# A change to a kernel

A Trainium2 kernel in raw Bass. Each change is traced through the code before it is run; then its result is given, and at the end why.

## The inputs

From the reference program:

~~~python
D_MODEL = 1024
BATCH = 1
SEQ = 512
DEPTH = 1
MIX_WIDTH = D_MODEL
ATTN_WIDTH = D_MODEL // 2
GDN_WIDTH = MIX_WIDTH - ATTN_WIDTH
DIFF_HEAD_DIM = 128
DIFF_QK_DIM = DIFF_HEAD_DIM // 2
DIFF_HEADS = ATTN_WIDTH // DIFF_HEAD_DIM
ATTN_BLOCK = 128
GDN_HEAD_DIM = 128
GDN_HEADS = GDN_WIDTH // GDN_HEAD_DIM
CONV_WIDTH = 4
GDN_CHUNK = 64
IN_COLS = 3 * ATTN_WIDTH + 4 * GDN_WIDTH + 2 * GDN_HEADS
N_KEYS = 128
N_EXPERTS = N_KEYS * N_KEYS
PEER_HEADS = 8
PEER_TOPK = 16
PEER_KEY_DIM = 256
PEER_HALF = PEER_KEY_DIM // 2
PEER_BLOCK = 128
MOD_CHUNKS = 6
NORM_EPS = 1e-6
NEG_INF = -1e30
kernel_name = "hymba_diffattn_gdn_peer_layer"
_drawn_inputs = setup_inputs
def setup_inputs(seed: int = 0) -> dict:
    key = jax.random.key(seed)
    ks = jax.random.split(key, 24)
    D = D_MODEL
    def nrm(k, shape, scale):
        return jax.random.normal(k, shape, jnp.float32) * scale
    dt = jnp.exp(jax.random.uniform(ks[10], (DEPTH, GDN_HEADS), jnp.float32,
                                    minval=math.log(1e-3), maxval=math.log(1e-1)))
    return {
        "x": nrm(ks[0], (BATCH, SEQ, D), 1.0),
        "c": nrm(ks[1], (BATCH, D), 1.0),
        "w_mod": nrm(ks[2], (DEPTH, D, MOD_CHUNKS * D), 0.5 * D ** -0.5),
        "b_mod": nrm(ks[3], (DEPTH, MOD_CHUNKS * D), 0.01),
        "pre_mix_gain": 1.0 + nrm(ks[4], (DEPTH, D), 0.02),
        "post_mix_gain": 1.0 + nrm(ks[5], (DEPTH, D), 0.02),
        "pre_ffn_gain": 1.0 + nrm(ks[6], (DEPTH, D), 0.02),
        "post_ffn_gain": 1.0 + nrm(ks[7], (DEPTH, D), 0.02),
        "w_in": nrm(ks[8], (DEPTH, D, IN_COLS), D ** -0.5),
        "conv_w": nrm(ks[9], (DEPTH, CONV_WIDTH, 3 * GDN_WIDTH), CONV_WIDTH ** -0.5),
        "a_log": jnp.log(jax.random.uniform(ks[11], (DEPTH, GDN_HEADS), jnp.float32,
                                             minval=1.0, maxval=16.0)),
        "dt_bias": dt + jnp.log(-jnp.expm1(-dt)),
        "lambda_q1": nrm(ks[12], (DEPTH, DIFF_QK_DIM), 0.1),
        "lambda_k1": nrm(ks[13], (DEPTH, DIFF_QK_DIM), 0.1),
        "lambda_q2": nrm(ks[14], (DEPTH, DIFF_QK_DIM), 0.1),
        "lambda_k2": nrm(ks[15], (DEPTH, DIFF_QK_DIM), 0.1),
        "attn_norm_gain": 1.0 + nrm(ks[16], (DEPTH, DIFF_HEAD_DIM), 0.02),
        "gdn_norm_gain": 1.0 + nrm(ks[17], (DEPTH, GDN_HEAD_DIM), 0.02),
        "w_out": nrm(ks[18], (DEPTH, MIX_WIDTH, D), MIX_WIDTH ** -0.5),
        "w_query": nrm(ks[19], (DEPTH, D, PEER_HEADS * PEER_KEY_DIM), D ** -0.5),
        "sub_keys": nrm(ks[20], (DEPTH, PEER_HEADS, 2, N_KEYS, PEER_HALF), PEER_HALF ** -0.5),
        "expert_down": nrm(ks[21], (DEPTH, N_EXPERTS, D), D ** -0.5),
        "expert_up": nrm(ks[22], (DEPTH, N_EXPERTS, D), D ** -0.5),
    }
def setup_inputs(seed=0):
    import zlib
    import numpy as np
    out = dict(_drawn_inputs(seed))
    spreads = {}
    factors = {'post_ffn_gain': 8.0, 'lambda_q2': 4.591, 'gdn_norm_gain': 3.018}
    for name, (base, spread) in spreads.items():
        noise = np.random.default_rng([zlib.crc32(name.encode()), seed]).standard_normal(out[name].shape)
        drawn = base * np.exp(spread * noise) if base else spread * noise
        out[name] = __import__('jax').numpy.asarray(drawn.astype(out[name].dtype))
    for name, factor in factors.items():
        out[name] = (out[name] * factor).astype(out[name].dtype)
    return out
~~~

## The kernel

This version passes the check below. Parts that the changes do not touch are left out, as marked.

~~~python
import math
from contextlib import ExitStack
import concourse.bass as bass
from concourse import mybir
F32 = mybir.dt.float32
F32R = mybir.dt.float32r
BF16 = mybir.dt.bfloat16
I32 = mybir.dt.int32
U32 = mybir.dt.uint32
ALU = mybir.AluOpType
ACT = mybir.ActivationFunctionType
AX_X = mybir.AxisListType.X
P = 128
D = 1024
SEQ = 512
KD = D // P
NB = SEQ // P
H = 4
HD = 128
QK = 64
CH = 128
NCH = SEQ // CH
CJ = 64
EPS = 1e-6
# ... lines 25 to 30 left out
T_VA, T_Z, T_KQ, T_GDN, T_OUT, T_QUERY = 0, 4, 8, 16, 28, 36
SLOT0 = T_KQ + 2
N_MOD = 48
T_DOWN = 52
T_UP = T_DOWN + N_TILES
T_ALL = T_UP + N_TILES
RAW = 4
SPLIT = 2
AHEAD = RAW + 2
WSLOT = 4
BEST = [9 + 24 * b for b in range(NB)]
NG = NB - 1
TD = NG * P
ROWS = 8
PICKS = PH * TOPK
APICK = 8
# ... lines 47 to 53 stand in the diff
WARM = 10
FINISH = (3, 0, 1, 2)
def mod_order(m):
    half, r = divmod(m, 24)
    return (3 * half + r % 2, r // 2) if r < 16 else (3 * half + 2, r - 16)
def build(nc, x, c, mod_tiles, mod_bias_col, gain_cols, in_tiles,
# ... lines 60 to 65 left out
    with ExitStack() as ctx:
# ... lines 67 to 77 left out
        ident = at("ident", [P, P], F32)
# ... lines 79 to 89 left out
        whi = at("whi", [P, SPLIT, D], F32R)
        wlo = at("wlo", [P, SPLIT, D], F32R)
        acts = cursor[0]
        act_hi = at("act_hi", [P, KD, SEQ], F32R)
        act_lo = at("act_lo", [P, KD, SEQ], F32R)
# ... lines 95 to 102 left out
        onat = at("onat", [P, NB, D], F32, cursor[0] - 4 * D * 4)
# ... lines 104 to 116 left out
        TT = at("TT", [P, NB, 512], F32)
# ... lines 118 to 125 left out
        vbeta = at("vbeta", [P, NB, 512], F32, after_t)
# ... lines 127 to 139 left out
        xij = at("xij", [P, 2, P], I32, after_t)
        LT = at("LT", [P, NB, 512], F32, acts)
        LM = at("LM", [P, NB, 512], F32)
        QKT = at("QKT", [P, NB, 512], F32)
        wT = at("wT", [P, NB, 512], F32)
# ... lines 145 to 150 stand in the diff
            return masks[:, m, :].unsqueeze(1).to_broadcast([P, H, P])
        def by_head(ap):
            return ap.rearrange("p (h n) -> p h n", h=H)
        conv_w = mrow[:, 0:48].rearrange("p (n j) -> p n j", n=12)
        hgain = mrow[:, 48:50]
# ... lines 156 to 165 left out
        VK_STEPS = (9, 11, 13, 15)
# ... lines 167 to 173 left out
        o_ms = gsm[:, 176:208]
        def heads(g0):
            return o_ms.rearrange("p (b g) -> p b g", b=NB)[:, :, g0:g0 + 4]
        alog4 = gsm[:, 208:212]
        dt4 = gsm[:, 212:216]
        bank = [ctx.enter_context(nc.psum_tensor(f"bank{i}", [P, 512], F32)) for i in range(8)]
        cursor[0] = phase
        S = at("S", [P, NB, 2 * PH, P], F32)
# ... lines 182 to 282 left out
        s_oa = sem("attn_out_copied")
# ... lines 284 to 290 left out
        s_tc = sem("inv_T_transpose_copied")
# ... lines 292 to 309 left out
        s_osq = sem("gdn_head_squares")
        s_asq = sem("attn_head_squares_then_roots")
        s_ams = sem("attn_mean_squares_then_inverse_roots")
        s_ona = sem("attn_heads_normed")
# ... lines 314 to 316 left out
        s_qkv = sem("scan_outputs")
        s_st = sem("scan_state")
        s_oc = sem("scan_out_copied")
        s_oms = sem("head_mean_squares")
        s_omr = sem("head_roots")
        s_on = sem("heads_normed")
        s_oT = sem("o_transposed")
        s_ohi = sem("o_hi")
        s_olo = sem("o_lo")
# ... lines 326 to 353 left out
        s_yb = sem("y_block_done")
# ... lines 355 to 370 left out
        def _(sp):
# ... lines 372 to 423 left out
            sp.wait_ge(s_on, NB)
# ... lines 425 to 438 left out
            def down_tiles(t0, count):
                with sp.Fori(0, count // 4) as i:
                    for j in range(4):
# ... lines 442 to 445 left out
                        slot = (T_DOWN + AHEAD + j) % RAW
                        dq(raw[:, slot, :], expert_tiles[t + AHEAD]).then_inc(s_raw[slot], 16)
# ... lines 448 to 464 left out
            def up_tile(t, j, raw_more, gates_more):
                slot = (T_UP + AHEAD + j) % RAW
                if raw_more:
                    sp.wait_ge(s_lo, t + (T_UP + AHEAD - RAW + 1))
                    dq(raw[:, slot, :], expert_tiles[t + (N_TILES + AHEAD)]).then_inc(s_raw[slot], 16)
# ... lines 470 to 493 left out
        def _(pool):
            g = nc.gpsimd
            g.memset(ident[:], 0.0)
            g.memset(ones[:], 1.0)
            g.memset(small[:, 0:1], EPS)
# ... lines 499 to 509 left out
            g.affine_select(out=ident[:], in_=ident[:], compare_op=ALU.not_equal, fill=1.0, base=0,
                            pattern=[[-1, P]], channel_multiplier=1).then_inc(s_pool, 1)
            def lo(n, j):
                pool.wait_ge(s_hi, n + 1)
                g.tensor_tensor(wlo[:, j % SPLIT, :], raw[:, j % RAW, :],
                                whi[:, j % SPLIT, :].bitcast(F32), ALU.subtract).then_inc(s_lo, 1)
            def lows(t0, t1):
                with pool.Fori(0, (t1 - t0) // RAW) as i:
                    for j in range(RAW):
                        lo(i * RAW + (t0 + j), t0 + j)
            def by_head(ap):
                return ap.rearrange("p (h n) -> p h n", h=H)
            pool.wait_ge(s_lo, T_KQ)
            lows(T_KQ, T_OUT)
            pool.wait_ge(s_sc, H * NB)
            g.memset(zeros[:], 0.0).then_inc(s_zm, 1)
            pool.wait_ge(s_kg, 2 * NB)
            for t in range(NB):
# ... lines 528 to 546 stand in the diff
                g.tensor_tensor(xn[:, b, :], xn[:, b, :], xs2[:, b, :], ALU.add).then_inc(s_x1[b], 1)
            lows(T_QUERY, T_DOWN)
            for n in range(T_DOWN, T_DOWN + 2):
                pool.wait_ge(s_hi, n + 1)
                g.tensor_tensor(wlo4[:, n % WSLOT, :], raw[:, n % RAW, :],
                                whi4[:, n % WSLOT, :].bitcast(F32), ALU.subtract).then_inc(s_lo, 1)
            act_cells = act_dram.rearrange("n p s -> (n p s)").unsqueeze(1)
            expert_rows = expert_tiles.rearrange("n p d -> (n p) d")
            gate_cells = gate_flat.unsqueeze(1)
# ... lines 556 to 592 left out
        def _(act):
            sc = nc.scalar
            def hi(n):
# ... lines 596 to 601 left out
                sc.copy(whi[:, n % SPLIT, :], raw[:, n % RAW, :]).then_inc(s_hi, 1)
# ... lines 603 to 605 left out
            sc.activation(rx[:, 0:1], eps_t, ACT.Sqrt)
            act.wait_ge(s_x, 16 * NB)
            for b in range(2):
                sc.activation(qkvT[:, 0:2, :], xn[:, b, :].rearrange("p (a n) -> p a n", a=2),
                              ACT.Square, accum_out=ssq[:, b:b + 1]).then_inc(s_ssq, 1)
                act.wait_ge(s_ssq, b + 1)
            act.wait_ge(s_xsd, 2)
            sc.activation(rstd, ssq, ACT.Sqrt, scale=1.0 / D, bias=eps_t).then_inc(s_rt, 1)
# ... lines 614 to 620 left out
            def h_made(k):
# ... lines 622 to 628 left out
                sc.activation(wk[:, k % 4, :], bank[k][:] if k < 2 else qkvT[:, k, :], ACT.Identity,
                              bias=bcol[:, 0, k:k + 1], scale=acol[:, 0, k:k + 1]).then_inc(s_hf, 1)
                act.wait_ge(s_hf, k + 1)
                sc.copy(act_hi[:, k, :], wk[:, k % 4, :]).then_inc(s_hhi, 1)
# ... lines 633 to 652 left out
            def shifted(half, buf):
                for k in range(KD + 1):
                    if k < KD and k % 2 == 0:
# ... lines 656 to 659 left out
                        sc.activation(buf[:, k % 4, :], bank[4 + k % 4][:], ACT.Identity,
                                      bias=bcol[:, half, k:k + 1],
                                      scale=acol[:, half, k:k + 1]).then_inc(s_hf, 1)
                    if k >= 1:
# ... lines 664 to 667 left out
                        sc.copy(act_hi[:, k - 1, :], buf[:, (k - 1) % 4, :]).then_inc(s_hhi, 1)
# ... lines 669 to 676 left out
            def kq_copy(n):
                act.wait_ge(s_used, n + 1)
                h = (n - T_KQ) // 2
                dst, scale = (qaT, QK ** -0.5) if (n - T_KQ) % 2 else (kaT, 1.0)
                sc.mul(dst[:, h, :], bank[n % 2][:], scale).then_inc(s_kq, 1)
# ... lines 682 to 693 left out
            def exps(i):
                act.wait_ge(s_mx, i + 1)
                n = (i % NB + 1) * P
                for m in range(2):
                    last = sc.activation(pr[:, i % 2, m, 0:n], pr[:, i % 2, m, 0:n], ACT.Exp,
                                         bias=asm[:, i % 2, 2 + m:3 + m],
                                         accum_out=asm[:, i % 2, 4 + m:5 + m])
# ... lines 701 to 707 left out
            for s in range(T_OUT - SLOT0):
# ... lines 709 to 715 left out
                if s in (10, 14):
# ... lines 717 to 723 left out
                    for n in range(4 * g, 4 * g + 4):
                        sc.activation(l2r[:, n, :], qkvT[:, n, :], ACT.Square).then_inc(s_sq, 1)
# ... lines 726 to 729 left out
            def inverse_norm(n):
                act.wait_ge(s_l2r, n + 1)
                r = l2r[:, L2_ORDER[n], :]
                sc.activation(r, r, ACT.Exp, scale=-0.5).then_inc(s_l2e, 1)
            for n in range(4):
                inverse_norm(n)
            for t in range(NB):
                act.wait_ge(s_du[0], t + 1)
                sc.activation(LM[:, t, :], LM[:, t, :], ACT.Exp, scale=-1.0).then_inc(s_de, 1)
# ... lines 739 to 749 left out
            for t in range(NB):
                act.wait_ge(s_LT, t + 1)
                sc.copy(LT[:, t, :], bank[t][:]).then_inc(s_LTc, 1)
                act.wait_ge(s_t1, t + 1)
                sc.copy(TT[:, t, :], bank[4 + t][:]).then_inc(s_td, 1)
            act.wait_ge(s_conv, 12)
            def silu_v(h):
# ... lines 757 to 762 stand in the diff
                if n >= NB:
                    act.wait_ge(s_tt, n - NB + 1)
                if n < 5 * NB:
                    sc.copy(PM[:, t, :], bank[t % 2][:]).then_inc(s_pc, 1)
                else:
# ... lines 768 to 773 stand in the diff
                    sc.copy(TT[:, m % NB, :], bank[4 + m % 2][:]).then_inc(s_tc, 1)
            for t in range(NB):
                act.wait_ge(s_uw, t + 1)
                if t == 0:
                    act.wait_ge(s_qg, 1)
                sc.copy(u[:, t, :], bank[2 * (t % 2)][:])
                sc.copy(wT[:, t, :], bank[2 * (t % 2) + 1][:]).then_inc(s_uwc, 1)
            def gate_copy(g):
                act.wait_ge(s_gsp, g + 1)
                for half in range(2):
# ... lines 784 to 819 stand in the diff
                                     accum_out=ssq2[:, 2 * b + half:2 * b + half + 1])
            for n in range(T_OUT + 4, T_OUT + 6):
                hi(n)
            for b in range(NB):
                y_square(b, 0)
            for n in range(T_OUT + 6, T_QUERY):
                hi(n)
            for b in range(NB + 1):
                if b < NB:
                    if b < NB - 1:
                        act.wait_ge(s_yb, b + 1)
                    else:
                        act.wait_ge(s_used, T_QUERY)
                    y_square(b, 1).then_inc(s_yq, 1)
                if b >= 1:
                    act.wait_ge(s_ym, b)
                    sc.activation(rstd[:, b - 1:b], rstd[:, b - 1:b], ACT.Sqrt).then_inc(s_yr, 1)
            def x1_square(b):
                act.wait_ge(s_x1[b], 1)
                sc.activation(osq[:, b * D:(b + 1) * D], xn[:, b, :], ACT.Square,
                              accum_out=ssq[:, b:b + 1]).then_inc(s_ssq, 1)
            def x1_sqrt(pair):
                act.wait_ge(s_msq, 1 + pair)
                r = rx[:, 2 * pair:2 * pair + 2]
                sc.activation(r, r, ACT.Sqrt).then_inc(s_rt, 1)
# ... lines 845 to 849 left out
            hi(T_QUERY)
# ... lines 851 to 855 left out
            hi(T_QUERY + 1)
            shifted(1, hfl2)
            for n in range(16):
                act.wait_ge(s_used, T_QUERY + n + 1)
# ... lines 860 to 862 left out
                hi(T_QUERY + n + 2)
# ... lines 864 to 912 left out
            def out_square(b, half):
                w = slice(half * 512, (half + 1) * 512)
                return sc.activation(yo[:, b, w], ysp[:, w] if b == NG else bank[2 * b + half][:],
                                     ACT.Square, accum_out=ssq2[:, 2 * b + half:2 * b + half + 1])
            for n, b in enumerate(FINISH):
                for half in range(2):
                    if b < NG:
                        act.wait_ge(s_yb, NB - 1 + 2 * b + half + 1)
# ... lines 921 to 925 left out
                sc.activation(rstd[:, b:b + 1], rstd[:, b:b + 1], ACT.Sqrt).then_inc(s_yr, 1)
        @block.tensor
        def _(pe):
            mm = nc.tensor.matmul
            def split_wait(n):
                pe.wait_ge(s_lo, n + 1)
            def column_tile(slot, out_bank, h_low=None, whi=whi, wlo=wlo):
                for k in range(KD):
                    if h_low is not None:
                        pe.wait_ge(s_hlo, h_low + k + 1)
                    w = slice(k * P, (k + 1) * P)
                    mm(out_bank[:], whi[:, slot, w], act_hi[:, k, :], start=(k == 0), stop=False)
                    mm(out_bank[:], whi[:, slot, w], act_lo[:, k, :], start=False, stop=False)
# ... lines 939 to 953 stand in the diff
                last.then_inc(s_used, 1)
            pe.wait_ge(s_pool, 1)
            pe.wait_ge(s_ssq, 1)
            for _ in range(WARM):
                mm(bank[0][:, 0:P], ident[:], ident[:], start=True, stop=True)
            pe.wait_ge(s_xs, 1)
            pe.wait_ge(s_xsd, 3)
            for k in range(KD):
                for b in range(NB):
                    last = nc.tensor.transpose(bank[k][:, b * P:(b + 1) * P],
                                               xn[:, b, k * P:(k + 1) * P], ident[:])
                last.then_inc(s_xT, 1)
            for n in range(T_KQ):
# ... lines 967 to 970 left out
                natural_tile(n % SPLIT, n // 2, bank[4:8] if n % 2 else bank[0:4])
            pe.wait_ge(s_nat, NB)
            pe.wait_ge(s_bas, 2)
            for k in range(KD):
                mm(bank[2][0:8, :], baw_hi[:, k, :], act_hi[:, k, :], start=(k == 0), stop=False)
                mm(bank[2][0:8, :], baw_hi[:, k, :], act_lo[:, k, :], start=False, stop=False)
                last = mm(bank[2][0:8, :], baw_lo[:, k, :], act_hi[:, k, :], start=False,
# ... lines 978 to 983 left out
            for b in range(NB):
                last = nc.tensor.transpose(bank[3][:, b * 8:b * 8 + 8], baT[:, b * P:(b + 1) * P],
                                           ident[0:8, 0:8])
            last.then_inc(s_ba, 1)
            def scores(i):
# ... lines 989 to 997 left out
                for m in range(2):
                    r = slice(m * QK, (m + 1) * QK)
                    last = mm(bank[2 + 2 * (i % 2) + m][:, 0:(b + 1) * P], qaT[r, h, b * P:(b + 1) * P],
                              kaT[r, h, 0:(b + 1) * P], start=True, stop=True)
                last.then_inc(s_sc, 1)
            def transposes(i):
# ... lines 1004 to 1006 left out
                for j in range(i % NB + 1):
                    last = nc.tensor.transpose(bank[6][:, j * P:(j + 1) * P],
                                               pr[:, i % 2, 0, j * P:(j + 1) * P], ident[:])
                last.then_inc(s_pt, 1)
            def values(i):
                h, b = divmod(i, NB)
                pe.wait_ge(s_ptc, i + 1)
                if i >= 1:
                    pe.wait_ge(s_oa, i)
                for j in range(b + 1):
                    last = mm(bank[7][:, 0:HD], pT[:, i % 2, j * P:(j + 1) * P],
                              va[:, j, h * HD:(h + 1) * HD], start=(j == 0), stop=(j == b))
# ... lines 1019 to 1047 left out
            def blk(t):
                return slice(t * P, (t + 1) * P)
# ... lines 1050 to 1052 left out
            pe.wait_ge(s_oa, H * NB)
            pe.wait_ge(s_gB, 1)
            mm(bank[7][:, 0:16], masks[:, M_U, :], g16(G_LOG), start=True, stop=True).then_inc(s_gc, 1)
# ... lines 1056 to 1115 left out
            def level_t(n):
# ... lines 1117 to 1120 left out
                else:
                    pe.wait_ge(s_tc, n - NB + 1)
# ... lines 1123 to 1126 left out
                for h in range(H):
                    last = mm(bank[2 + t % 2][:, hs(h)], TT[:, t, hs(h)], PM[:, t, hs(h)],
                              start=True, stop=True)
                last.then_inc(s_tt, 1)
            def t_transposes(n):
                t = n % NB
                pe.wait_ge(s_tm, n + 1)
                if n >= 2:
                    pe.wait_ge(s_tc, n - 1)
                for h in range(H):
                    last = nc.tensor.transpose(bank[4 + t % 2][:, hs(h)], Tm[:, t, hs(h)], ident[:])
                last.then_inc(s_tr, 1)
            def join_p(t):
# ... lines 1140 to 1142 left out
                for h in range(H):
                    last = mm(bank[t % 2][CJ:P, h * CJ:(h + 1) * CJ], LT[:, t, h * HD + CJ:(h + 1) * HD],
                              Tm[:, t, h * HD:h * HD + CJ], start=True, stop=True)
                last.then_inc(s_pp, 1)
            def join_t(t):
                pe.wait_ge(s_pc, 5 * NB + t + 1)
                pe.wait_ge(s_tc, 4 * NB + t + 1)
# ... lines 1150 to 1153 left out
                for h in range(H):
                    last = mm(bank[2 + t % 2][0:CJ, h * CJ:(h + 1) * CJ], PM[CJ:P, t, h * CJ:(h + 1) * CJ],
                              TT[CJ:P, t, h * HD + CJ:(h + 1) * HD], start=True, stop=True)
                last.then_inc(s_tt, 1)
            for n in range(6 * NB + 1):
# ... lines 1159 to 1168 left out
                if n in QK_STEPS:
                    qk_products(QK_STEPS.index(n))
                if n in VK_STEPS:
                    vk_transposes(VK_STEPS.index(n))
            for t in range(NB):
# ... lines 1174 to 1179 left out
                for h in range(H):
                    mm(bank[2 * (t % 2)][:, hs(h)], TT[:, t, hs(h)], vbeta[:, t, hs(h)], start=True, stop=True)
                for h in range(H):
                    last = mm(bank[2 * (t % 2) + 1][:, hs(h)], kbeg[:, t, hs(h)], TT[:, t, hs(h)],
                              start=True, stop=True)
                last.then_inc(s_uw, 1)
            def gate_row(g):
                for k in range(KD):
# ... lines 1188 to 1194 stand in the diff
                pe.wait_ge(s_st, c + 1)
                for h in range(H):
                    last = mm(bank[0][:, hs(h)], wT[:, c, hs(h)], state[:, hs(h)], start=True, stop=True)
                last.then_inc(s_wS, 1)
                if c == 0:
                    pe.wait_ge(s_qg, 1)
                if c >= 2:
                    pe.wait_ge(s_oc, c - 1)
                for h in range(H):
                    mm(bank[2 + c % 2][:, hs(h)], qkvT[:, h, blk(c)], state[:, hs(h)], start=(h == 0),
                       stop=False, skip_group_check=True)
                pe.wait_ge(s_vn, c + 1)
                if c < NCH - 1:
                    for h in range(H):
                        last = mm(bank[1][:, hs(h)], kdec[:, c, hs(h)], vnew[:, hs(h)], start=True, stop=True)
                    last.then_inc(s_kv, 1)
                for h in range(H):
# ... lines 1212 to 1235 stand in the diff
                    head_transposes(k)
            for n in range(T_OUT + 2, T_QUERY):
                out_tile(n)
            pe.wait_ge(s_xs, 2)
            pe.wait_ge(s_xs1, NB - 1)
            for k in range(KD):
# ... lines 1242 to 1246 left out
                for b in range(NB):
                    last = nc.tensor.transpose(bank[4 + k % 4][:, blk(b)], xs2[:, b, blk(k)], ident[:])
                last.then_inc(s_xT, 1)
            def key_scores(n):
# ... lines 1251 to 1255 left out
                for b in range(NB):
                    last = mm(bank[4 + n % 2][:, blk(b)], qTs[:, n % 2, blk(b)], keys[:, n, :],
                              start=True, stop=True)
                last.then_inc(s_qs, 1)
            for n in range(17):
                if n < 16:
                    split_wait(T_QUERY + n)
# ... lines 1263 to 1286 left out
            def up_half(j, b, half, start, stop):
                a = blk(b)
                w = slice(half * 512, (half + 1) * 512)
                o = bank[2 * b + half][:]
                mm(o, chi[:, j % WSLOT, a], whi4[:, j % WSLOT, w], start=start, stop=False,
                   skip_group_check=True)
                mm(o, chi[:, j % WSLOT, a], wlo4[:, j % WSLOT, w], start=False, stop=False,
                   skip_group_check=True)
                return mm(o, clo[:, j % WSLOT, a], whi4[:, j % WSLOT, w], start=False, stop=stop,
# ... lines 1296 to 1312 left out
            for b in range(NG):
                for half in range(2):
# ... lines 1315 to 1319 left out
                    last.then_inc(s_yb, 1)
        @block.vector
        def _(dve):
            v = nc.vector
            tt, ts, stt = v.tensor_tensor, v.tensor_scalar, v.scalar_tensor_tensor
# ... lines 1325 to 1348 left out
            ts(negm[:], rel[:], 0.0, NEG, ALU.is_lt, ALU.mult).then_inc(s_xij, 1)
            def mod_tile(m):
                if m == 0:
                    dve.wait_ge(s_cc, 1)
                part, k = mod_order(m)
                t, landed, count = mod_slot(m)
                dve.wait_ge(landed, count)
                v.tensor_tensor_reduce(out=t, in0=t, in1=gate_f[:], scale=1.0, scalar=0.0, op0=ALU.mult,
                                       op1=ALU.add, accum_out=modcol[:, part, k:k + 1]).then_inc(s_modu, 1)
# ... lines 1358 to 1370 left out
            def low(half, k, buf):
                dve.wait_ge(s_hhi, KD * half + k + 1)
                tt(act_lo[:, k, :], buf[:, k % 4, :], act_hi[:, k, :].bitcast(F32),
                   ALU.subtract).then_inc(s_hlo, 1)
            def weight_low(n):
                dve.wait_ge(s_hi, n + 1)
                tt(wlo[:, n % SPLIT, :], raw[:, n % RAW, :], whi[:, n % SPLIT, :].bitcast(F32),
                   ALU.subtract).then_inc(s_lo, 1)
            dve.wait_ge(s_x, 16 * NB)
            for b in range(2, NB):
                v.tensor_tensor_reduce(out=qkvT[:, 2 * b:2 * b + 2, :].rearrange("p a n -> p (a n)"),
                                       in0=xn[:, b, :], in1=xn[:, b, :], scale=1.0, scalar=0.0, op0=ALU.mult,
                                       op1=ALU.add, accum_out=ssq[:, b:b + 1]).then_inc(s_xsd, 1)
            dve.wait_ge(s_c, 16 * 3)
            for q in range(4):
                for m in range(4 * q, 4 * q + 4):
                    mod_tile(m)
                    if m == 0:
                        dve.wait_ge(s_rt, 1)
                        v.reciprocal(rstd, rstd).then_inc(s_rst, 1)
# ... lines 1391 to 1405 left out
            tt(baw_lo[:], baw[:], baw_hi[:].bitcast(F32), ALU.subtract).then_inc(s_bas, 1)
# ... lines 1407 to 1449 left out
            def biased(i):
# ... lines 1451 to 1464 left out
                ts(asm[:, i % 2, 2:4], asm[:, i % 2, 0:2], -1.0, None, ALU.mult).then_inc(s_mx, 1)
# ... lines 1466 to 1476 left out
            def attn_out(i):
                h, b = divmod(i, NB)
                dve.wait_ge(s_av, i + 1)
                v.tensor_copy(onat[:, b, h * HD:(h + 1) * HD],
                              bank[7][:, 0:HD]).then_inc(s_oa, 1)
            v.drain()
            def decay_spread():
                v.tensor_copy(gB[:], g16(G_LOG).unsqueeze(2).to_broadcast([P, 16, P])).then_inc(s_gB, 1)
            for s in range(T_OUT - SLOT0):
# ... lines 1486 to 1489 left out
                if SLOT0 + s == T_OUT - 1:
                    dve.wait_ge(s_used, T_OUT)
# ... lines 1492 to 1501 left out
            for t in range(NB):
                dve.wait_ge(s_row, t + 1)
                row = by_head(bank[ROW_BANK[t]][:])
                for out, m, ready in ((LM, M_NOT_STRICT, s_du[0]), (QKT, M_NOT_U, s_du[1])):
                    for h in range(H):
                        last = stt(out=out[:, t, h * HD:(h + 1) * HD], in0=row[:, h, :],
                                   scalar=g16(G_CUM)[:, 4 * t + h:4 * t + h + 1], in1=masks[:, m, :],
                                   op0=ALU.subtract, op1=ALU.add)
                    last.then_inc(ready, 1)
                tt(g16(G_DEC)[:, 4 * t:4 * t + 4], row[:, :, CH - 1], g16(G_CUM)[:, 4 * t:4 * t + 4],
                   ALU.subtract)
                last = v.tensor_copy(g_last[:, 4 * t:4 * t + 4], row[:, :, CH - 1])
            last.then_inc(s_du[1], 1)
            def qk_normed(n):
                dve.wait_ge(s_l2e, n + 1)
                c = L2_ORDER[n]
                stt(out=qkvT[:, c, :], in0=qkvT[:, c, :], scalar=HD ** -0.5 if c < 4 else 1.0,
                    in1=l2r[:, c, :], op0=ALU.mult, op1=ALU.mult).then_inc(s_l2n, 1)
            def first_level(t):
                dve.wait_ge(s_kg, t + 1)
                dve.wait_ge(s_de, t + 1)
                for h in range(H):
                    w = slice(h * HD, (h + 1) * HD)
                    last = stt(out=LM[:, t, w], in0=LM[:, t, w],
# ... lines 1526 to 1529 left out
                tt(by_head(Tm[:, t, :]), by_head(LM[:, t, :]), mask4(M_FIRST), ALU.mult)
                v.drain()
                tt(by_head(Tm[:, t, :]), ident[:].unsqueeze(1).to_broadcast([P, H, P]),
                   by_head(Tm[:, t, :]), ALU.subtract).then_inc(s_t0, 1)
# ... lines 1534 to 1539 left out
            def masked(n):
# ... lines 1541 to 1543 left out
                tt(by_head(LM[:, t, :]), by_head(LT[:, t, :]), mask4(MT + 1 + k), ALU.mult).then_inc(s_lm, 1)
# ... lines 1545 to 1556 left out
            def scaled_vk(t):
                dve.wait_ge(s_vt, t + 1)
                tt(by_head(vbeta[:, t, :]), by_head(bank[6][:]), bc(g16(G_BETA), t), ALU.mult)
                tt(by_head(kbeg[:, t, :]), by_head(bank[7][:]), bc(g16(G_BEXP), t), ALU.mult)
                tt(by_head(kdec[:, t, :]), by_head(bank[7][:]), bc(g16(G_DEC), t),
                   ALU.mult).then_inc(s_vtd, 1)
            def updated(n):
                k, t = divmod(n, NB)
                dve.wait_ge(s_tt, n + 1)
                tt(Tm[:, t, :], Tm[:, t, :], bank[2 + t % 2][:], ALU.subtract).then_inc(s_tm, 1)
            def joined(t):
                dve.wait_ge(s_tt, 5 * NB + t + 1)
                ts(by_head(TT[0:CJ, t, :])[:, :, CJ:HD],
                   bank[2 + t % 2][0:CJ, 0:H * CJ].rearrange("p (h n) -> p h n", h=H), -1.0, None,
                   ALU.mult).then_inc(s_td, 1)
            for n in range(5 * NB):
                updated(n)
# ... lines 1574 to 1585 stand in the diff
                ts(rows, rows, 1.0 / HD, EPS, ALU.mult, ALU.add).then_inc(s_oms, 1)
            def gated_heads(t):
                dve.wait_ge(s_osq, t + 1)
                o = onat[:, t, 512:1024]
                tt(o, o, zs[:, t, :], ALU.mult)
            def normed_heads(t):
                dve.wait_ge(s_omr, t + 1)
                rows = o_ms[:, 8 * t + 4:8 * t + 8]
                o = onat[:, t, 512:1024]
                v.reciprocal(rows, rows)
# ... lines 1596 to 1601 stand in the diff
            for c in range(NCH):
# ... lines 1603 to 1619 stand in the diff
                    normed_heads(c - 2)
            normed_heads(NB - 2)
# ... lines 1622 to 1634 stand in the diff
                dve.wait_ge(s_yq, b + 1)
                tt(rstd[:, b:b + 1], ssq2[:, 2 * b:2 * b + 1], ssq2[:, 2 * b + 1:2 * b + 2], ALU.add)
                v.drain()
                ts(rstd[:, b:b + 1], rstd[:, b:b + 1], 1.0 / D, EPS, ALU.mult, ALU.add).then_inc(s_ym, 1)
            def block_root(b):
                dve.wait_ge(s_yr, b + 1)
                v.reciprocal(rstd[:, b:b + 1], rstd[:, b:b + 1])
                v.drain()
            def y_gated(b):
                for half in range(2):
                    w = slice(half * 512, (half + 1) * 512)
                    last = stt(out=xs2[:, b, w], in0=bank[4 * half + b][:], scalar=rstd[:, b:b + 1],
# ... lines 1647 to 1652 left out
            def x1_mean(pair):
                dve.wait_ge(s_ssq, 4 + 2 * pair)
                w = slice(2 * pair, 2 * pair + 2)
                ts(rx[:, w], ssq[:, w], 1.0 / D, EPS, ALU.mult, ALU.add).then_inc(s_msq, 1)
            def x1_root(pair):
                dve.wait_ge(s_rt, 2 + pair)
                w = slice(2 * pair, 2 * pair + 2)
                v.reciprocal(rx[:, w], rx[:, w]).then_inc(s_rx, 1)
            def x1_scaled(b):
                ts(xs2[:, b, :], xn[:, b, :], rx[:, b:b + 1], None, ALU.mult).then_inc(s_xs1, 1)
# ... lines 1663 to 1689 left out
            for k in range(0, KD, 2):
# ... lines 1691 to 1693 left out
                ts(hfl2[:, (k + 1) % 4, :], bank[4 + (k + 1) % 4][:], acol[:, 1, k + 1:k + 2], bcol[:, 1, k + 1:k + 2],
# ... lines 1695 to 1703 left out
            def splits(count):
                for _ in range(count):
                    n = split[0]
                    dve.wait_ge(s_hi, n + 1)
                    tt(wlo4[:, n % WSLOT, :], raw[:, n % RAW, :], whi4[:, n % WSLOT, :].bitcast(F32),
                       ALU.subtract).then_inc(s_lo, 1)
# ... lines 1710 to 1747 left out
            def merge(b):
# ... lines 1749 to 1762 left out
                junk = cand[:].rearrange("p h n -> p (h n)").rearrange("p (k n) -> p k n", n=P)
# ... lines 1764 to 1772 left out
            def retrieve(b):
# ... lines 1774 to 1789 left out
                tt(best[:], best[:], gsum[:, 0:PH].unsqueeze(2).to_broadcast([P, PH, TOPK]),
                   ALU.subtract).then_inc(s_best, 1)
# ... lines 1792 to 1838 left out
            def clo_of(t):
                dve.wait_ge(s_chi, t + 1)
                tt(clo[:, t % WSLOT, :], coef[:, t % WSLOT, :], chi[:, t % WSLOT, :].bitcast(F32),
                   ALU.subtract).then_inc(s_clo, 1)
            def add_row(k):
# ... lines 1844 to 1851 left out
                if k == 0:
                    ts(ysp[:], rows[:, 0, :], c, None, ALU.mult).then_inc(s_axpy, 1)
# ... lines 1854 to 1876 left out
            def finish(n):
# ... lines 1878 to 1881 left out
                ts(rstd[:, b:b + 1], rstd[:, b:b + 1], 1.0 / D, EPS, ALU.mult, ALU.add).then_inc(s_ym, 1)
# ... lines 1883 to 1948 left out
~~~

## The check

Each version is built for the chip and then run in the instruction-level simulator with its race detector on. The run must end, and the outputs must be finite and agree with the reference within bounds. A version can fail by a data race, a semaphore race, a deadlock, NaN or inf, wrong values, a read of memory that it has not written, or a refusal by the build. The simulator fills memory that was never written with NaN and refuses most reads of bytes that still belong to an earlier tile.

## Change 1, to the kernel above

~~~diff
--- before.py
+++ after.py
@@ -47,7 +47,8 @@
 MGROUP = 32
 DOWN_BANK = (6, 7, 4, 5)
 GATE_TILE = 116
-GATE_BANK = (6, 0)
+GATE_BANK = (4, 0)
+ASQ_STEPS = (3, 5, 7, 8)
 CELLS = N_TILES * P * TD
 SGROUP = 8
 LAST = 2
@@ -145,6 +146,10 @@
         egT = at("egT", [P, NB, 512], F32, cursor[0] - NB * 512 * 4)
         gB = at("gB", [P, 16, P], F32, cursor[0] - NB * 512 * 4)
         carried = vbeta[:, 0, :]
+        def o_hi(k):
+            return act_hi[:, k, :] if k < 4 else act_lo[:, k - 4, :]
+        def o_lo(k):
+            return act_hi[:, k + 4, :] if k < 4 else act_lo[:, k, :]
         M_NOT_STRICT, M_NOT_U, M_U, M_FIRST, MT = 0, 1, 2, 3, 4
         M_STRICT = M_NOT_U
         def mask4(m):
@@ -528,19 +533,16 @@
                 q = qkvT[:, 0:H, t * P:(t + 1) * P]
                 last = g.tensor_tensor(q, q, by_head(egT[:, t, :]), ALU.mult)
             last.then_inc(s_qg, 1)
+            for n in range(T_OUT, T_OUT + 2):
+                lo(n, n)
             pool.wait_ge(s_uw, NB)
             for c in range(NCH - 1):
                 pool.wait_ge(s_st, c + 1)
                 g.tensor_tensor(by_head(carried), by_head(state[:]),
                                 g_last[:, 4 * c:4 * c + 4].unsqueeze(2).to_broadcast([P, H, P]),
                                 ALU.mult).then_inc(s_car, 1)
-                if c == 1:
-                    pool.wait_ge(s_ams, 2)
-                for b in {1: (0,), 2: (1, 2, 3)}.get(c, ()):
-                    o = by_head(onat[:, b, 0:512])
-                    g.tensor_tensor(o, o, o_ms[:, 8 * b:8 * b + 4].unsqueeze(2).to_broadcast([P, H, P]),
-                                    ALU.mult).then_inc(s_ona, 1)
-            lows(T_OUT, T_QUERY)
+            for n in range(T_OUT + 2, T_QUERY):
+                lo(n, n)
             pool.wait_ge(s_xr, 16 * NB)
             for b in (0, 2):
                 pool.wait_ge(s_yg, b // 2 + 1)
@@ -757,6 +759,12 @@
                 last = sc.activation(qkvT[:, 8 + h, :], qkvT[:, 8 + h, :], ACT.Silu)
                 if h == H - 1:
                     last.then_inc(s_silu, 1)
+            def head_squares(b, g0, junk):
+                for g in range(g0, g0 + H):
+                    last = sc.activation(junk[:, b, (g % H) * HD:(g % H + 1) * HD],
+                                         onat[:, b, g * HD:(g + 1) * HD], ACT.Square,
+                                         accum_out=o_ms[:, 8 * b + g:8 * b + g + 1])
+                return last
             for n in range(6 * NB):
                 t = n % NB
                 act.wait_ge(s_pp, n + 1)
@@ -768,6 +776,15 @@
                     sc.copy(PM[CJ:P, t, 0:H * CJ], bank[t % 2][CJ:P, 0:H * CJ]).then_inc(s_pc, 1)
                 if n in V_STEPS:
                     silu_v(V_STEPS.index(n))
+                if n in ASQ_STEPS:
+                    b = ASQ_STEPS.index(n)
+                    act.wait_ge(s_oa, H * NB)
+                    last = head_squares(b, 0, vbeta)
+                    if b == NB - 1:
+                        last.then_inc(s_asq, 1)
+                if n == 11:
+                    act.wait_ge(s_ams, 1)
+                    sc.activation(heads(0), heads(0), ACT.Sqrt).then_inc(s_asq, 1)
                 if 2 <= n < 5 * NB + 2:
                     m = n - 2
                     act.wait_ge(s_tr, m + 1)
@@ -784,36 +801,29 @@
                     last = sc.copy((gate_m, gate_f)[g][:, half * 512:(half + 1) * 512],
                                    bank[GATE_BANK[g] + half][:])
                 last.then_inc(s_gate, 1)
-            def head_squares(b, g0):
-                for g in range(g0, g0 + H):
-                    last = sc.activation(TT[:, b, (g % H) * HD:(g % H + 1) * HD],
-                                         onat[:, b, g * HD:(g + 1) * HD], ACT.Square,
-                                         accum_out=o_ms[:, 8 * b + g:8 * b + g + 1])
-                return last
+            def o_rounded(k):
+                act.wait_ge(s_oT, k + 1)
+                sc.activation(o_hi(k), bank[6 + k % 2][:], ACT.Identity,
+                              scale=hgain[:, k // 4:k // 4 + 1]).then_inc(s_ohi, 1)
+            o_rounded(0)
+            o_rounded(1)
             gate_copy(0)
-            for b in range(NB):
-                last = head_squares(b, 0)
-            last.then_inc(s_asq, 1)
-            sc.drain()
             for c in range(NCH):
                 act.wait_ge(s_qkv, c + 1)
                 sc.copy(onat[:, c, 512:1024], bank[2 + c % 2][:]).then_inc(s_oc, 1)
+                if c < 2:
+                    o_rounded(2 + c)
                 act.wait_ge(s_oc, c + 1)
-                head_squares(c, H).then_inc(s_osq, 1)
-                if c == 0:
-                    act.wait_ge(s_ams, 1)
-                    sc.activation(heads(0), heads(0), ACT.Sqrt).then_inc(s_asq, 1)
+                head_squares(c, H, TT).then_inc(s_osq, 1)
                 for n in (c - 1, c) if c == NCH - 1 else (c - 1,):
                     if n >= 0:
                         act.wait_ge(s_oms, n + 1)
                         rows = o_ms[:, 8 * n + 4:8 * n + 8]
                         sc.activation(rows, rows, ACT.Sqrt).then_inc(s_omr, 1)
-            for k in range(KD):
+            for k in range(4, KD):
                 if k in (4, 6):
                     hi(T_OUT + k // 2)
-                act.wait_ge(s_oT, k + 1)
-                g = hgain[:, k // 4:k // 4 + 1]
-                sc.activation(act_hi[:, k, :], bank[6 + k % 2][:], ACT.Identity, scale=g).then_inc(s_ohi, 1)
+                o_rounded(k)
             def y_square(b, half):
                 return sc.activation(osq[:, (2 * b + half) * 512:(2 * b + half + 1) * 512],
                                      bank[4 * half + b][:], ACT.Square,
@@ -939,15 +949,18 @@
                     last = mm(out_bank[:], wlo[:, slot, w], act_hi[:, k, :], start=False,
                               stop=(k == KD - 1))
                 last.then_inc(s_used, 1)
-            def natural_tile(slot, q, banks, block_done=None):
+            def natural_tile(slot, q, banks, block_done=None, a_hi=lambda k: act_hi[:, k, :],
+                             a_lo=lambda k: act_lo[:, k, :], scan_copied=False):
                 for b in range(NB):
+                    if scan_copied and b == 2:
+                        pe.wait_ge(s_oc, NCH)
                     for kk in range(2):
                         k = 2 * q + kk
                         w = slice(kk * 512, (kk + 1) * 512)
                         a = slice(b * P, (b + 1) * P)
-                        mm(banks[b][:], act_hi[:, k, a], whi[:, slot, w], start=(k == 0), stop=False)
-                        mm(banks[b][:], act_hi[:, k, a], wlo[:, slot, w], start=False, stop=False)
-                        last = mm(banks[b][:], act_lo[:, k, a], whi[:, slot, w], start=False,
+                        mm(banks[b][:], a_hi(k)[:, a], whi[:, slot, w], start=(k == 0), stop=False)
+                        mm(banks[b][:], a_hi(k)[:, a], wlo[:, slot, w], start=False, stop=False)
+                        last = mm(banks[b][:], a_lo(k)[:, a], whi[:, slot, w], start=False,
                                   stop=(k == KD - 1))
                     if block_done is not None and b < NB - 1:
                         last.then_inc(block_done, 1)
@@ -1188,7 +1201,20 @@
                     last = mm(bank[GATE_BANK[g] + k // 4][:, blk(k % 4)],
                               gcol[:, g, k:k + 1].to_broadcast([P, P]), ident[:], start=True, stop=True)
                 last.then_inc(s_gsp, 1)
+            def head_transposes(k):
+                if k == 0:
+                    pe.wait_ge(s_ona, NB)
+                if k == 4:
+                    pe.wait_ge(s_on, NB)
+                if k >= 2:
+                    pe.wait_ge(s_olo, k - 1)
+                for b in range(NB):
+                    last = nc.tensor.transpose(bank[6 + k % 2][:, blk(b)], onat[:, b, blk(k)], ident[:])
+                last.then_inc(s_oT, 1)
+            head_transposes(0)
+            head_transposes(1)
             pe.wait_ge(s_gcol, 1)
+            pe.wait_ge(s_tc, 5 * NB)
             gate_row(0)
             pe.wait_ge(s_uwc, NB)
             for c in range(NCH):
@@ -1212,24 +1238,14 @@
                     last = mm(bank[2 + c % 2][:, hs(h)], QKT[:, c, hs(h)], vnew[:, hs(h)],
                               start=False, stop=True, skip_group_check=True)
                 last.then_inc(s_qkv, 1)
+                if c < 2:
+                    head_transposes(2 + c)
             pe.wait_ge(s_gate, 1)
-            def head_transposes(k):
-                if k == 0:
-                    pe.wait_ge(s_ona, NB)
-                if k == 4:
-                    pe.wait_ge(s_on, NB)
-                if k >= 2:
-                    pe.wait_ge(s_olo, k - 1)
-                for b in range(NB):
-                    last = nc.tensor.transpose(bank[6 + k % 2][:, blk(b)], onat[:, b, blk(k)], ident[:])
-                last.then_inc(s_oT, 1)
             def out_tile(n):
                 split_wait(n)
                 pe.wait_ge(s_olo, KD if n >= T_OUT + 4 else 2 * (n - T_OUT) + 2)
                 natural_tile(n % SPLIT, n % 4, bank[0:4] if n < T_OUT + 4 else bank[4:8],
-                             s_yb if n == T_QUERY - 1 else None)
-            for k in range(4):
-                head_transposes(k)
+                             s_yb if n == T_QUERY - 1 else None, o_hi, o_lo, n == T_OUT)
             for n in range(T_OUT, T_OUT + 2):
                 out_tile(n)
                 for k in range(2 * (n - T_OUT) + 4, 2 * (n - T_OUT) + 6):
@@ -1574,12 +1590,22 @@
                 if n in QK_STEPS:
                     decayed_qk(QK_STEPS.index(n))
                 if n in VK_STEPS:
+                    if n == VK_STEPS[0]:
+                        dve.wait_ge(s_asq, 1)
+                        ts(heads(0), heads(0), 1.0 / HD, EPS, ALU.mult, ALU.add).then_inc(s_ams, 1)
                     scaled_vk(VK_STEPS.index(n))
+                if n == VK_STEPS[3]:
+                    dve.wait_ge(s_asq, 2)
+                    v.reciprocal(heads(0), heads(0))
                 if n + NB < 5 * NB:
                     v.drain()
                     masked(n + NB)
             for t in range(NB):
                 joined(t)
+            for b in range(NB):
+                o = by_head(onat[:, b, 0:512])
+                tt(o, o, o_ms[:, 8 * b:8 * b + 4].unsqueeze(2).to_broadcast([P, H, P]),
+                   ALU.mult).then_inc(s_ona, 1)
             def mean_squares(t):
                 dve.wait_ge(s_osq, t + 1)
                 rows = o_ms[:, 8 * t + 4:8 * t + 8]
@@ -1596,6 +1622,10 @@
                 v.drain()
                 tt(by_head(o), by_head(o), rows.unsqueeze(2).to_broadcast([P, H, P]),
                    ALU.mult).then_inc(s_on, 1)
+            def o_remainder(k):
+                dve.wait_ge(s_ohi, k + 1)
+                stt(out=o_lo(k), in0=bank[6 + k % 2][:], scalar=hgain[:, k // 4:k // 4 + 1],
+                    in1=o_hi(k).bitcast(F32), op0=ALU.mult, op1=ALU.subtract).then_inc(s_olo, 1)
             for m in range(24, 26):
                 mod_tile(m)
             dve.wait_ge(s_uwc, NB)
@@ -1603,17 +1633,15 @@
                 dve.wait_ge(s_wS, c + 1)
                 tt(vnew[:], u[:, c, :], bank[0][:], ALU.subtract).then_inc(s_vn, 1)
                 if c == 0:
-                    dve.wait_ge(s_asq, 1)
-                    ts(heads(0), heads(0), 1.0 / HD, EPS, ALU.mult, ALU.add).then_inc(s_ams, 1)
-                if c == 1:
-                    dve.wait_ge(s_asq, 2)
-                    v.reciprocal(heads(0), heads(0)).then_inc(s_ams, 1)
+                    o_remainder(0)
                 if c >= 1:
                     mean_squares(c - 1)
                 if c < NCH - 1:
                     dve.wait_ge(s_car, c + 1)
                     dve.wait_ge(s_kv, c + 1)
                     tt(state[:], carried, bank[1][:], ALU.add).then_inc(s_st, 1)
+                if c < NCH - 1:
+                    o_remainder(c + 1)
                 if c >= 1:
                     gated_heads(c - 1)
                 if c >= 2:
@@ -1622,13 +1650,9 @@
             mean_squares(NB - 1)
             gated_heads(NB - 1)
             normed_heads(NB - 1)
-            for m in range(26, 30):
-                mod_tile(m)
-            for k in range(KD):
-                dve.wait_ge(s_ohi, k + 1)
-                stt(out=act_lo[:, k, :], in0=bank[6 + k % 2][:], scalar=hgain[:, k // 4:k // 4 + 1],
-                    in1=act_hi[:, k, :].bitcast(F32), op0=ALU.mult, op1=ALU.subtract).then_inc(s_olo, 1)
-            for m in range(30, 40):
+            for k in range(4, KD):
+                o_remainder(k)
+            for m in range(26, 40):
                 mod_tile(m)
             mod_columns(1, 0, KD)
             def block_mean(b):
~~~

### Trace

1. Hunks in order.
- Constants: `GATE_BANK` goes from (6, 0) to (4, 0), and `ASQ_STEPS` is new.
- `o_hi`/`o_lo` map the eight head columns onto `act_hi`/`act_lo`.
- Pool: `lo(28)` and `lo(29)` move before `s_uw`. The attention normalising leaves Pool. `lo(30..35)` replaces the hardware loop.
- ACT: attention squares go to steps 3, 5, 7, 8 with `vbeta` as junk, and their Sqrt to n=11. `o_rounded(0..3)` goes around and into the scan. A `sc.drain()` is removed.
- PE: `natural_tile` takes operand functions and `scan_copied`. `head_transposes(0..3)` moves earlier, and `s_tc >= 5*NB` is added.
- DVE: attention mean at n=9, reciprocal at n=15, `s_ona` products after `joined`, `o_remainder` in the scan, and mod tiles 26..29 after it.

2. Does the new map overwrite live scan data? `act_hi` and `act_lo` are 8*512*4 = 16 KiB each. `LT`, `LM`, `QKT`, `wT` are 8 KiB each, laid from `acts`. So LT = act_hi[0:4], LM = act_hi[4:8], QKT = act_lo[0:4], wT = act_lo[4:8].
For k=0..3, hi goes to LT and lo to LM. For k=4..7, hi goes to QKT and lo to wT. All sixteen pairs are distinct, and every one is F32R.
The early half touches only LT and LM.

3. Are LT and LM dead then? ACT writes `o_hi(0)` after `s_oT >= 1`. PE transposes only after `s_ona >= NB`, and DVE gives that after all `joined(t)`, which wait for `s_tt` up to 24. PE's `join_t` waits for ACT's `s_pc` of `join_p`, the last LT reader. The LM products come earlier on PE, and their `s_pp` results have been copied.
LT and LM are finished. For k=4, `pe.wait_ge(s_on, NB)` follows the whole scan in PE order, so QKT and wT are finished too.

4. Attention squares. `act.wait_ge(s_oa, H * NB)` covers every write to the attention half of `onat`. The squares write `vbeta[:, b]` and `o_ms`. The first `scaled_vk` is at DVE n=9, behind `dve.wait_ge(s_asq, 1)`, given by ACT after b=3 at n=8. The junk and the real vbeta are therefore ordered.
Does another early buffer share vbeta's bytes at n=3? `xij` does, and its use belongs to the setup. The remaining layout lines are left out. The printed DVE loop holds `updated`, `decayed_qk`, `scaled_vk`, `masked` and the new operations on `heads(0)`, so no q/k norm read stands inside it; how the norms before it stand against ACT n=3 cannot be read.

5. Can the added waits cycle? ACT n=8 needs `s_pp >= 9` and `s_tt >= 5`. DVE n=9 waits for `s_tt >= 10` and then `s_asq >= 1`; ACT n=8 does not need DVE n=9.
ACT n=11 waits for `s_ams >= 1` after `s_pp >= 12`. DVE n=9 needs PE's `level_t(9)`, fed by `s_pc` 10 from ACT n=9 and `s_tc` 6 from ACT n=7. `scaled_vk(0)` also needs PE's VK transposes at step 9. PE could not have passed step 9 with V unfinished while ACT's later steps need later `s_pp`, so no new V dependency reaches beyond n=11.
DVE n=15 waits for `s_asq` 2, given at ACT n=11. No cycle.

6. The skill's VectorE page warns that DRAIN between operations does not make a same-engine read-after-write safe. The reciprocal at n=15 is followed by explicit `v.drain()`, because 15+4=19 < 20, and by many operations before `o_ms` is read. ACT's Sqrt reads what DVE wrote, after `s_ams`. The increments are 2 on `s_asq` and 1 on `s_ams`, and the Pool wait for 2 is gone.

7. Removed `sc.drain()`: it separated two sets of junk writes to TT. Attention junk is now in vbeta, and `head_squares(c, H, TT)` uses a new TT block each time. PE read TT in the u/w loop before it could give `s_qkv`. Nothing remains for that drain to separate.

8. PSUM 6 and 7. `scaled_vk` reads them on DVE before `s_ona`, so transposes 0 and 1 may write. Transposes 2 and 3 wait for `s_olo` 1 and 2. `o_remainder` waits for `s_ohi`, so ACT's read is finished and the two readers never overlap. The remainder has one PSUM tensor and one SBUF tensor, both legal.
PSUM 4 and 5: `gate_row(0)` waits for `s_tc >= 20`, and copies m=0..19 are exactly 20. Out tiles 32 and up reuse 4..7 after `s_gate >= 1` and `s_olo >= 8`.

9. Scan by hand.
- c=0: PE gives wS, DVE gives vn, PE gives kv and qkv, then transpose 2 waits for `s_olo` 1. DVE's `o_remainder(0)` needs only `s_ohi` 1. ACT copies the output, then rounds 2 after `s_oT` 3. DVE updates the state, then does remainder 1 on `s_ohi` 2.
- c=1: `mean_squares(0)` needs `s_osq` 1, reached after ACT's round 2. PE's transpose 3 has `s_olo` 2. ACT rounds 3; DVE does remainder 2 with `s_ohi` 3.
- c=2: remainder 3 with `s_ohi` 4.
- c=3: no remainder.

The tail covers 4..7, so `s_olo` totals 8. The chain moves at each step.

10. Out tile 28 writes banks 0..3. Bank 0's last reader is covered by `s_vn` 4, and bank 1's by `s_st` 4. Banks 2 and 3 need the ACT copies: `pe.wait_ge(s_oc, NCH)` before b=2 supplies this. It reads columns 0 and 1, with `s_olo` 2. Tile 29 needs 4, tile 30 needs 6, tile 31 needs 8. `hi(30)` comes at k=4 and `hi(31)` at k=6, after tiles 28 and 29 have been issued ahead of transposes 4 and 6. No circular wait is printed.

11. Pool. `lo(28)` needs `s_hi` 29. No `hi(28)` stands in the printed inverse or scan code, and the first printed `hi` after the scan is `hi(30)`, so 28 and 29 must come earlier, in left-out lines. wlo slots are 0 and 1, raw slots 0 and 1. `n % RAW` for 30..35 gives 2, 3, 0, 1, 2, 3, as before.
`carried` is written only after `s_uw`, when PE has read vbeta.

12. Mod tiles 26..29 now follow remainder 7, which depends on `hi(31)` and raw tile 31. If SP held that load behind `s_modu` of these tiles, a cycle would exist. SP's order is left out. Tile 31's slot is free at `s_lo` 28, long before the scan, which gives no sign of such an order. `gate_copy(0)` writes `gate_m`, not `gate_f`, which the mod reductions still read.

13. Weighing: no printed line produces a fault. The riskiest new access is the write of `o_hi`/`o_lo` over LT and LM before and during the scan, closed by `pe.wait_ge(s_ona, NB)` behind `joined`. Next is vbeta as junk, closed on its later side by `dve.wait_ge(s_asq, 1)`. What remains is unseen layout around vbeta and SP's order. The forecast is that the version will pass.

Verdict before the run: it passes the check (chance of passing: 80 in 100).

### Result

The version passed the check. It also gave the right result on a Trainium2 chip.

## Why change 1 passed

A near version failed with a data race:

~~~text
PsumBankConflict: PSUM bank conflict (core 0): PE WRITE(bank2) and the earlier Activation READ(bank2) both use PSUM bank 2, partitions 0-31, and nothing orders them: the earlier instruction is Activation instruction #269 and engine PE is only synchronized with Activation instructions through #268.
Prior Instruction I-3522 : ACT TensorCopy wait:S[scan_outputs]>=3 out=[dt.float32@onat_70_set+2560:[[4096, 128], [1, 512]]] in=[dt.float32@bank2_set:[[512, 128], [1, 512]]]  update:S[scan_out_copied]++1
[cut]
~~~

From that version to this one:

~~~diff
--- before.py
+++ after.py
@@ -951,6 +951,8 @@
                 last.then_inc(s_used, 1)
             def natural_tile(slot, q, banks, block_done=None, a_hi=lambda k: act_hi[:, k, :],
-                             a_lo=lambda k: act_lo[:, k, :]):
+                             a_lo=lambda k: act_lo[:, k, :], scan_copied=False):
                 for b in range(NB):
+                    if scan_copied and b == 2:
+                        pe.wait_ge(s_oc, NCH)
                     for kk in range(2):
                         k = 2 * q + kk
@@ -1244,5 +1246,5 @@
                 pe.wait_ge(s_olo, KD if n >= T_OUT + 4 else 2 * (n - T_OUT) + 2)
                 natural_tile(n % SPLIT, n % 4, bank[0:4] if n < T_OUT + 4 else bank[4:8],
-                             s_yb if n == T_QUERY - 1 else None, o_hi, o_lo)
+                             s_yb if n == T_QUERY - 1 else None, o_hi, o_lo, n == T_OUT)
             for n in range(T_OUT, T_OUT + 2):
                 out_tile(n)
~~~

The change lets out tile 28 start early. Apart from `split_wait(28)` for its weights, its operand wait inside `out_tile` is `s_olo` at 2. Before the change, the ACT operations that round the head columns all stood behind all scan copies on ACT, so `s_olo` also implied that banks 2 and 3 had been read. Now `s_olo` 2 comes from `o_remainder(1)` at c=0, while ACT still has to copy the outputs of c=2 from bank 2 and c=3 from bank 3. PE's own scan waits reach only `s_oc` 2 at c=3.

The near version shows the gap. PE WRITE(bank2) meets ACT #269, the copy waiting for `scan_outputs` at 3, which is c=2. PE is ordered only through #268. That is likely the Sqrt on row block 0, seen through `s_omr`, `normed_heads(0)` and `s_vn` 4. The writer is likely tile 28's first matmul at b=2.

The passing version adds `if scan_copied and b == 2: pe.wait_ge(s_oc, NCH)`, enabled by `n == T_OUT`. The count 4 covers both copies. Banks 0 and 1 need no such wait: their last DVE readers are covered by `s_vn` 4 and `s_st` 4. The deciding rule, in the PSUM skill page and the message, is that two engines' accesses to one bank and quadrant must be ordered. The chip run of this version was right; the near version on a chip is not run.

The trace in hindsight. The forecast was right. Step 10 decided it: banks 2 and 3 need the ACT copies, and `pe.wait_ge(s_oc, NCH)` before b=2 supplies that order. Recounted: `s_olo` thresholds 2, 4, 6, 8 for tiles 28 to 31, twenty `s_tc` copies, and `s_lo` 28 for tile 31's raw slot all agree with the code.

Step 13 ranked the LT and LM overwrite as riskiest; the near run points to the bank reuse in step 10 instead. Steps 4, 11 and 12 rested on left-out lines: the buffers sharing vbeta's bytes, the place of `hi(28)` and `hi(29)`, and SP's load order. The pass settles that none of these fails the check, and the chip run gave the right result.

To carry over. When work that once followed a whole scan is moved into it, recheck each PSUM bank the next matmuls overwrite: a semaphore that used to imply the last copies may now be reached before them, so the consumer needs a wait that covers the last copies, here the copy's own final count.
